# A change to a kernel

A Trainium2 kernel in Tile. Each change is traced through the code before it is run; then its result is given, and at the end why.

## The inputs

From the reference program:

~~~python
D_MODEL = 1024
BATCH = 1
SEQ = 256
DEPTH = 2
HEAD_DIM = 64
QBLK = 128
SPARSE_QCHUNK = 32
NEG_INF = -1e30
EPS = 1e-6
NSA_HEADS = 4
CMP_BLOCK = 32
CMP_STRIDE = 16
CMP_HIDDEN = 256
SEL_BLOCK = 64
SEL_TOPK = 8
NSA_WINDOW = 512
FORCE_BONUS = 1e4
SWA_HEADS = 4
SWA_KV_HEADS = 2
SWA_WINDOW = 128
MOBA_HEADS = 4
MOBA_BLOCK = 256
MOBA_TOPK = 3
MLA_HEADS = 4
MLA_Q_RANK = 384
MLA_KV_RANK = 128
MLA_NOPE = 64
MLA_ROPE = 32
MLA_V = 64
ROPE_THETA = 10000.0
N_BRANCH = 4
BRANCH_WIDTH = 256
N_GROUPS = 4
EXPERTS_PER_GROUP = 8
N_EXPERTS = N_GROUPS * EXPERTS_PER_GROUP
TOPK_IN_GROUP = 2
D_EXPERT = 256
MOE_BLOCK = 128
QK_NSA_Q = 0
QK_NSA_KC = 1
QK_NSA_KS = 2
QK_NSA_KW = 3
QK_SWA_Q = 4
QK_SWA_K = 5
QK_MOBA_Q = 6
QK_MOBA_K = 7
QK_MLA_Q = 8
QK_MLA_K = 9
N_QK = 10
D_IN = sum(IN_SIZES)
kernel_name = 'hybrid_nsa_swa_moba_mla_hmoe_trunk'
_drawn_inputs = setup_inputs
def setup_inputs(seed: int = 0) -> dict:
    key = jax.random.key(seed)
    ks = jax.random.split(key, 24)
    f32 = jnp.float32
    L = DEPTH
    D = D_MODEL
    def nrm(k, shape, fan_in, s=1.0):
        return (s * fan_in ** -0.5) * jax.random.normal(k, shape, f32)
    def gain(k, shape):
        return 1.0 + 0.05 * jax.random.normal(k, shape, f32)
    return {
        'x': jax.random.normal(ks[0], (BATCH, SEQ, D), f32),
        'c': jax.random.normal(ks[1], (BATCH, D), f32),
        'w_ada': nrm(ks[2], (L, D, 6 * D), D, 0.5),
        'b_ada': 0.02 * jax.random.normal(ks[3], (L, 6 * D), f32),
        'norm_gain': gain(ks[4], (L, 2, D)),
        'w_in': nrm(ks[5], (L, D, D_IN), D),
        'qk_gain': gain(ks[6], (L, N_QK, HEAD_DIM)),
        'cmp_pe': 0.02 * jax.random.normal(ks[7], (L, 2, CMP_BLOCK, HEAD_DIM), f32),
        'cmp_w1': nrm(ks[8], (L, 2, CMP_BLOCK * HEAD_DIM, CMP_HIDDEN), CMP_BLOCK * HEAD_DIM),
        'cmp_w2': nrm(ks[9], (L, 2, CMP_HIDDEN, HEAD_DIM), CMP_HIDDEN),
        'swa_sinks': jax.random.normal(ks[10], (L, SWA_HEADS), f32),
        'lat_gain_q': gain(ks[11], (L, MLA_Q_RANK)),
        'lat_gain_kv': gain(ks[12], (L, MLA_KV_RANK)),
        'rope_gain': gain(ks[13], (L, 2, MLA_ROPE)),
        'w_uq': nrm(ks[14], (L, MLA_Q_RANK, MLA_HEADS * (MLA_NOPE + MLA_ROPE)), MLA_Q_RANK),
        'w_ukv': nrm(ks[15], (L, MLA_KV_RANK, MLA_HEADS * (MLA_NOPE + MLA_V)), MLA_KV_RANK),
        'w_branch': nrm(ks[16], (L, N_BRANCH, BRANCH_WIDTH, D), BRANCH_WIDTH),
        'w_out': nrm(ks[17], (L, D, D), D),
        'w_coarse': nrm(ks[18], (L, D, N_GROUPS), D),
        'b_coarse': 0.01 * jax.random.normal(ks[19], (L, N_GROUPS), f32),
        'w_fine': nrm(ks[20], (L, D, N_EXPERTS), D),
        'b_fine': 0.01 * jax.random.normal(ks[21], (L, N_EXPERTS), f32),
        'w13': nrm(ks[22], (L, N_EXPERTS, D, 2 * D_EXPERT), D),
        'w2': nrm(ks[23], (L, N_EXPERTS, D_EXPERT, D), D_EXPERT),
    }
def setup_inputs(seed=0):
    import zlib
    import numpy as np
    out = dict(_drawn_inputs(seed))
    spreads = {}
    factors = {'qk_gain': 5.55,
     'cmp_pe': 8.0,
     'swa_sinks': 14.029,
     'lat_gain_q': 8.0,
     'lat_gain_kv': 6.852,
     'rope_gain': 7.624,
     'b_coarse': 7.047,
     'b_fine': 8.0}
    for name, (base, spread) in spreads.items():
        noise = np.random.default_rng([zlib.crc32(name.encode()), seed]).standard_normal(out[name].shape)
        drawn = base * np.exp(spread * noise) if base else spread * noise
        out[name] = jnp.asarray(drawn.astype(out[name].dtype))
    for name, factor in factors.items():
        out[name] = (out[name] * factor).astype(out[name].dtype)
    return out
~~~

## The kernel

This version passes the check below. Parts that the changes do not touch are left out, as marked.

~~~python
import math
from contextlib import ExitStack
import concourse.bass as bass
import concourse.tile as tile
from concourse import mybir
from concourse.bass import ds
from concourse._compat import with_exitstack
FT = mybir.dt.float32
FR = mybir.dt.float32r
BF = mybir.dt.bfloat16
I32 = mybir.dt.int32
U32 = mybir.dt.uint32
# ... lines 13 to 18 left out
NE, DE = 32, 256
# ... lines 20 to 25 left out
C_ID, C_IOTA, C_EI, C_SL, C_TABLES, C_TRI, C_N = 0, 128, 192, 224, 230, 1190, 1318
# ... lines 27 to 107 left out
class Clock:
# ... lines 109 to 123 left out
    def ready(self, a):
        lo, hi = self.span(a)
        return max([t for x, y, t, _ in self.parts.get(a.tensor.name, ()) if x < hi and y > lo], default=0.0)
# ... lines 127 to 135 left out
    def free(self, name):
        return max([self.used.get(name, 0.0)] + [u for _, _, _, u in self.parts.get(name, ())])
# ... lines 138 to 167 left out
            sbuf = all(a.tensor.name[:2] not in ("at", "mm") for a in [out] + ins)
# ... lines 169 to 172 left out
    def note(self, e, name, args, kw):
# ... lines 174 to 182 left out
        for a in outs:
            lo, hi = self.span(a)
            s = max([s, self.used.get(a.tensor.name, 0.0)] + [u for x, y, _, u in self.parts.get(a.tensor.name, ())
# ... lines 186 to 213 left out
def kernel_body(ctx, tc, x_in, c_in, w_ada, b_ada, norm_gain, w_in, qk_gain, cmp_pe, cmp_w1, cmp_w2,
                      swa_sinks, lat_gain_q, lat_gain_kv, rope_gain, w_uq, w_ukv, w_branch, w_out,
                      w_coarse, b_coarse, w_fine, b_fine, w13, w2, consts, out):
    nc = tc.nc
    M = Clock()
    V, A, G, T = (Engine(M, e, g) for e, g in zip("VAGP", (nc.vector, nc.scalar, nc.gpsimd, nc.tensor)))
    SL = _slopes()
    cst = ctx.enter_context(tc.tile_pool(name="cst", bufs=1))
    sb = ctx.enter_context(tc.tile_pool(name="sb", bufs=1))
# ... lines 223 to 233 left out
    def at(shape, dt=FT):
        t = ps.tile(shape, dt, name="at", tag="at", bufs=4)
        M.tile("at", 4, t.tensor.name)
# ... lines 237 to 241 left out
    plan, tiles, free = [], {}, {"ring": NRING, "pg": 0}
# ... lines 243 to 245 left out
    hold = [None]
    def advance():
        while nxt[0] < len(plan) and plan[nxt[0]][0] != hold[0]:
            key, dmas, tag = plan[nxt[0]]
            if tag == "any":
                tag = "ring" if free["ring"] or free["pg"] < 2 else "pg"
            m = 2 if tag == "pg" and len(dmas[0]) == 5 else 1
            if free[tag] < m:
                return
            free[tag] -= m
            if tag == "ring":
                t = [T_("ring", [128, 2048])]
            else:
                t = [pg([128, 1024]) for _ in range(m)]
            if len(t) == 1 and len(dmas[0]) == 5:
                dmas = [(0, 2048, dmas[0][2], dmas[0][4])]
            for i, d in enumerate(dmas):
                o0, o1, n, src = d[:4]
                d = t[0][:, o0:o1] if m == 1 else t[i]
                nc.sync.dma_start(d.rearrange("p (k n) -> p k n", n=n) if n else d, src)
            tiles[key] = t[0] if m == 1 else t
            M.t["D"] = max([M.t["D"]] + [M.free(a.tensor.name) for a in t]) + (1.5 if tag == "pg" and m == 1 else 2.9)
            for a in t:
                M.known(a, M.t["D"] + 2.0)
            nxt[0] += 1
    def done(key):
# ... lines 272 to 276 left out
        advance()
# ... lines 278 to 286 left out
    def plan_key(key):
        kind, l = key[0], key[1]
        if kind == "ada":
            _, _, g, k = key
            two(key, 1024, w_ada, (l * D + k * 256) * 6 * D + g * 1024, 6 * D, "ring" if g < 2 else "any")
        elif kind == "in":
            _, _, c, hf = key
# ... lines 294 to 299 left out
        elif kind == "cmp":
            _, _, i, hf = key
            unit(key, (0, 2048, 256, dap(cmp_w1, ((l * 2 + i) * 2048 + hf * 1024) * 256,
                                         [[256, 128], [128 * 256, 8], [1, 256]])))
        elif kind == "mla":
            unit(key, (0, 1152, 384, dap(w_uq, l * 384 * 384, [[384, 128], [128 * 384, 3], [1, 384]])),
                 (1152, 1664, None, dap(w_ukv, l * 128 * 512, [[512, 128], [1, 512]])))
        elif kind == "br":
            two(key, 1024, w_branch, (l * 4 + key[2]) * 256 * D, D)
        elif kind == "out":
            _, _, n, hf = key
            two(key, 512, w_out, (l * D + hf * 512) * D + n * 512, D)
        elif kind == "w13":
            _, _, e, hf = key
            two(key, 1024, w13, ((l * NE + e) * D + hf * 512) * 512, 1024)
        else:
            _, _, e, k = key
            if e % 8 < LAST:
# ... lines 318 to 323 left out
    X = {}
    K = cst.tile([128, C_TABLES], FT, name="K")
# ... lines 326 to 329 left out
    def load_rows(l, eng):
        t = prow[l] = T_("smb", [R_N, 128])
        eng.dma_start(t[R_NORM:R_NORM + 16], dap(norm_gain, l * 2 * D, [[128, 16], [1, 128]]))
        eng.dma_start(t[R_QK:R_QK + 10].rearrange("p (a b) -> p a b", a=2),
                      dap(qk_gain, l * 640, [[64, 10], [0, 2], [1, 64]]))
        yield
        eng.dma_start(t[R_LQ:R_LQ + 3], dap(lat_gain_q, l * 384, [[128, 3], [1, 128]]))
        eng.dma_start(t[R_LKV:R_LKV + 1], dap(lat_gain_kv, l * 128, [[128, 1], [1, 128]]))
        yield
        eng.dma_start(t[R_PE:R_PE + 32], dap(cmp_pe, l * 4096, [[128, 32], [1, 128]]))
        yield
        for i in range(2):
            r = R_TWOS + 8 if i else R_B
            eng.dma_start(t[r:r + 16], dap(b_ada, (6 * l + 3 * i) * D, [[128, 16], [1, 128]]))
# ... lines 344 to 358 left out
    def load_rest():
# ... lines 360 to 370 left out
        for _ in load_rows(1, A):
            yield
        A.dma_start(tri_f, consts[:, C_TRI:C_TRI + 128])
    ID = K[:, C_ID:C_ID + 128]
    one = cst.tile([128, 1], FT, name="one")
    V.memset(one, 1.0)
    ones = one.to_broadcast([128, 128])
    prm, prs, mlg, nsink = [], [], [], []
    def params(l):
        p = mmb()[:, 0:R_N]
        T.transpose(p, prow[l], ID[0:R_N, 0:R_N])
# ... lines 382 to 384 left out
        for j in range(2):
            for h in range(2):
                T.matmul(p[64 * h:64 * h + 64, j], prow[l][:, j::2], ID[0:R_N, 0:R_N], start=True, stop=True)
# ... lines 388 to 396 left out
    def slopes(l):
        s = cst.tile([128, 6], FT, name=f"prs{l}")
        for b, r in enumerate((0, 4, 6)):
            V.tensor_tensor(s[:, 2 * b:2 * b + 2], K[:, C_SL + 2 * b:C_SL + 2 * b + 2],
                            prm[l][:, R_QK + r:R_QK + r + 1].to_broadcast([128, 2]), op=OP.mult)
# ... lines 402 to 431 left out
    def silu_c():
        c = at([128, 8])
        T.transpose(c, crow, ID[0:8, 0:8])
        th, u = sm(8), sm(8)
        A.activation(th, c, AF.Tanh, scale=0.5)
# ... lines 437 to 440 left out
    V.tensor_tensor(strips, ID[:, 0:64:32], ID[:, 64:128:32], op=OP.add)
    evens = cst.tile([128, 64], FT, name="evens")
    for i in range(2):
        V.tensor_tensor(evens[:, 32 * i:32 * i + 32], ID[:, 64 * i:64 * i + 32], ID[:, 64 * i + 32:64 * i + 64], op=OP.add)
    strips_b = cst.tile([128, 2], FT, name="strips_b")
    V.tensor_tensor(strips_b, strips, ID[:, 1:64:32], op=OP.add)
# ... lines 447 to 461 left out
    def strip_columns(r, rows, p=None, twos=False):
        p = at([128, 2, 4]) if p is None else p[:, 0:8].rearrange("p (j b) -> p j b", j=2)
        for b in range(4):
            T.matmul(p[:, :, b], by_twos(r, b) if twos else r[:, 128 * b:128 * b + 128], rows, start=True, stop=True)
        return p.rearrange("p j b -> p (j b)")
    def ada_pe(l, part):
        st = {}
        def mm(k):
            if k == 0:
                st["p"] = mmb()
            for j in range(4):
                kt = 2 * k + j // 2
                T.matmul(st["p"][32 * j:32 * j + 32], cs[:, kt:kt + 1].to_broadcast([128, 32]),
                         piece(("ada", l, part, k), 512 * j, 512), start=k == 0, stop=k == 3)
            done(("ada", l, part, k))
        def evac():
            st["r"] = T_("gt", [128, 512])
            A.activation(st["r"], st["p"], AF.Copy)
# ... lines 480 to 484 left out
        def rows(n):
# ... lines 486 to 488 left out
            T.matmul(p, strips_b[:, n:n + 1].to_broadcast([128, 128]), st["r"], start=True, stop=True)
            A.activation(MOD[l, "g2"][:, 512 * n:512 * n + 512], p, AF.Copy)
        u = [(None, lambda k=k: mm(k), ("ada", l, part, k), 0.9) for k in range(4)]
        u.append((None, evac, None, 0))
        return u + ([(None, lambda n=n: rows(n), None, 0) for n in range(2)] if part == 5 else [(None, cols, None, 0)])
    def ada_v(l, part, pool=False):
        st = {}
        def mul(k, i):
# ... lines 497 to 500 left out
            if pool:
                first = k == i == 0 and part != 2
                A.activation(a if first else w, w, AF.Copy, scale=c)
# ... lines 504 to 506 left out
            elif k == i == 0 and part != 2:
# ... lines 508 to 512 left out
        def sums():
            p = mmb()
            for n in range(2):
                T.matmul(p[64 * n:64 * n + 64], one.to_broadcast([128, 64]), st["a"][:, 512 * n:512 * n + 512], start=True,
                         stop=True)
            st["r"] = T_("gt", [128, 512])
            A.activation(st["r"], p, AF.Copy)
        def cols():
            put(l, part, strip_columns(st["r"], ID[:, 0:128:64], twos=part > 2))
        def rows():
            for n in range(2):
# ... lines 524 to 526 left out
                A.activation(a, p, AF.Copy, scale=0.5)
            MOD[l, "g1"] = st["a"]
        u = [(None, lambda k=k, i=i: mul(k, i), ("ada", l, part, k), 0) for k in range(4) for i in range(2)]
        return u + [(None, f, None, 0) for f in ((rows,) if part == 2 else (sums, cols))]
# ... lines 531 to 535 left out
    def router_bias(l):
        r = T_("smb", [128, 40])
        def products():
            t = T_("gt", [128, KT, 40])
            V.tensor_tensor(t, wr, MOD[l, "sh2"][:, :, None].to_broadcast([128, KT, 40]), op=OP.mult)
            V.tensor_reduce(r, t.rearrange("p k e -> p e k"), axis=AX.X, op=OP.add)
# ... lines 542 to 550 left out
    def rstd_of(ss, eng=None):
        s2 = sm(2)
        V.tensor_reduce(s2, ss.rearrange("p (s t) -> p t s", t=2), axis=AX.X, op=OP.add)
        return rsqrt(s2, 2, 1.0 / D, eng or V)
    def transpose_bank(src, q, twos=False):
        p = at([128, 2, 256])
        for i in range(2):
            for t in range(2):
                kt = 2 * q + i
                T.transpose(p[:, i, 128 * t:128 * t + 128],
                            by_twos(src[t], kt) if twos else src[t][:, 128 * kt:128 * kt + 128], ID)
        return p
    XT = {}
    def norms(l):
        H["ss"] = sm(4)
        for n in range(2):
            for t in range(2):
                square_sum(H["ss"], t, n, X[t][:, 512 * n:512 * n + 512])
        XT["rs"] = rstd_of(H["ss"])
        XT["d"] = T_("gt", [128, 2, 128])
        for t in range(2):
            V.tensor_scalar(XT["d"][:, t], ID, XT["rs"][:, t:t + 1], None, op0=OP.mult)
    def norm_row():
# ... lines 574 to 577 left out
        A.activation(XT["r"], p[:, 0:256], AF.Copy)
    def turn(n):
        for q in (2 * n, 2 * n + 1):
            XT[q] = transpose_bank(X, q)
    def split(hi, lo, src, eng=None):
        A.activation(hi, src, AF.Copy)
# ... lines 584 to 610 left out
    def chunk_fin(c):
        lo, n = CH[c]
        def f(p):
            for t in range(2):
                for a, b, to, at_ in DEST:
# ... lines 616 to 626 left out
                    A.activation((VV[to] if to in VV else R[to])[:, t, k:k + j - i], src, AF.Copy)
# ... lines 628 to 631 left out
    def shift_row(l):
        p = mmb()
        for k in range(KT):
            j = k % 4
            w = tiles[("in", l, 0, k // 4)][:, j * 512:j * 512 + 512]
            T.matmul(p[32 * j:32 * j + 32], MOD[l, "sh1"][:, k:k + 1].to_broadcast([128, 32]), w, start=k < 4, stop=k > 3)
# ... lines 638 to 640 left out
        A.activation(r, p, AF.Copy)
        XT["sr"] = r
    def shift_rows():
        p = at([128, 512])
        T.matmul(p, four[:, 0:1].to_broadcast([128, 128]), XT["sr"], start=True, stop=True)
        XT["sr"] = XT["page"][:, 512:1024]
        A.activation(XT["sr"], p, AF.Copy)
# ... lines 648 to 656 left out
    def unnormed(l, kt):
        hi, lo = (H[i][kt // 4][:, kt % 4] for i in ("uh", "ul"))
        a = MOD[l, "A1"][:, kt:kt + 1]
        A.activation(hi, XT[kt // 2][:, kt % 2], AF.Copy, scale=a)
# ... lines 661 to 666 left out
        A.activation(hi, g, AF.Identity, bias=b)
# ... lines 668 to 710 left out
    def out_units(l):
        st = {"w": {}}
        def mixed_t(f):
# ... lines 714 to 718 left out
            if f and not (SEQ and l in SEQ):
                for _ in range(P2):
                    REC[l].append("g")
                free["pg"] += P2
                advance()
# ... lines 724 to 729 left out
        def mm(f, k, c0, c1):
            if f == 0 and k == 0:
                st["acc", c0] = [mmb()[:, 0:c1 - c0], mmb()[:, 0:c1 - c0]]
            w = st["w"].pop((f, k, c0))[:, :, 0:c1 - c0]
            hi, lo = st["m", f]
            for t in range(2):
                for j, (a, b) in enumerate(((lo, 0), (hi, 0), (hi, 1))):
                    T.matmul(st["acc", c0][t], a[:, k, 128 * t:128 * t + 128], w[:, b],
                             start=f == 0 and k == 0 and j == 0, stop=f == 1 and k == 3 and j == 2)
            if f == 1 and k == 3:
                residual1(l, c0, c1, st["acc", c0])
# ... lines 741 to 746 left out
    def prep(raw, n, groups):
# ... lines 748 to 753 left out
        V.tensor_reduce(ss.rearrange("p (t h) -> p t h", t=2), sq.rearrange("p t (h d) -> p t h d", d=64),
                        axis=AX.X, op=OP.add)
# ... lines 756 to 758 left out
        for col, heads, copies, dst in groups:
            h0 = col // 64
            for t in range(2):
                o = xn[:, t, dst:dst + 64 * heads * copies].rearrange("p (h c d) -> p h c d", c=copies, d=64)
                i = r4[:, t, h0:h0 + heads, None, :].to_broadcast([128, heads, copies, 64])
                s = y[:, t, h0:h0 + heads, None, None].to_broadcast([128, heads, copies, 64])
# ... lines 765 to 767 left out
    def pairs(xn, col, n, dst, gain):
        p = at([128, 2, 256])
        for i in range(n):
            for t in range(2):
                T.transpose(p[:, i, 128 * t:128 * t + 128], xn[:, t, col + 128 * i:col + 128 * i + 128], ID)
# ... lines 773 to 777 left out
    def scores(qf, kf, i):
        p = [at([128, 384]) for _ in range(2)]
# ... lines 780 to 794 left out
    def exps(s, m3, i, sinks):
# ... lines 796 to 798 left out
        if sinks is not None:
            V.tensor_tensor(m3, m3, sinks[1][:, None, 2 * i:2 * i + 2].to_broadcast([128, 2, 2]), op=OP.min)
            es = sm(4)
            G.tensor_tensor(es.rearrange("p (t e) -> p t e", t=2), m3,
                            sinks[0][:, None, 2 * i:2 * i + 2].to_broadcast([128, 2, 2]), op=OP.add)
# ... lines 804 to 812 left out
    def attend(qf, kf, vf, slopes, table, take, gate=None, sinks=None):
# ... lines 814 to 825 left out
        def s4(i, d):
            s, rc = d["s"], d["rc"]
            for e in range(2):
                for c0, c1, t in ((0, 128, 0), (128, 384, 1)):
                    A.activation(s[:, e, c0:c1], s[:, e, c0:c1], AF.Copy, scale=rc[:, 2 * t + e:2 * t + e + 1])
        def s5(i, d):
            s = d["s"]
            d["p"] = at([128, 2, 256]), at([128, 2, 128])
            for e in range(2):
                for b in range(2):
                    T.transpose(d["p"][0][:, e, 128 * b:128 * b + 128], s[:, e, 128 * b:128 * b + 128], ID)
            for e in range(2):
                T.transpose(d["p"][1][:, e], s[:, e, 256:384], ID)
        def s6(i, d):
            pt = pg([128, 768])
            d["pa"], d["pb"] = pt[:, 0:512].rearrange("p (e c) -> p e c", e=2), pt[:, 512:768].rearrange("p (e c) -> p e c", e=2)
            A.activation(d["pa"], d["p"][0], AF.Copy)
            A.activation(d["pb"], d["p"][1], AF.Copy)
# ... lines 844 to 867 left out
    def bc(r8):
        return r8.rearrange("p (t h) -> p t h", t=2)[:, :, :, None].to_broadcast([128, 2, 4, 32])
# ... lines 870 to 881 left out
    def g_nsa(l):
# ... lines 883 to 886 left out
        for t in range(2):
            G.tensor_copy(kv[:, t].rearrange("p (i c d) -> p i c d", i=2, c=2),
                          raw[:, t, 256:384].rearrange("p (i d) -> p i d", i=2)[:, :, None, :]
                          .to_broadcast([128, 2, 2, 64]))
# ... lines 891 to 898 left out
        for i in range(2):
            for t in range(2):
                T.transpose(p[:, i, 128 * t:128 * t + 128], kv[:, t, 128 * i:128 * i + 128], ID)
# ... lines 902 to 911 left out
        yield [compressed(l, kT2, qT, gg, oa),
               attend(lambda h: half(qT, h), lambda h: half(kT, h, 0), lambda h, k: VV["A"][:, k, 0:64],
                      SL[0], C_DM, lambda i, o: A.activation(ob[:, i], o, AF.Copy), gate=gg[:, 1])]
# ... lines 915 to 922 left out
    def compressed(l, kT2, qT, gg, oa):
        X = pg([128, 2, 16, 32])
        G.memset(X[:, :, :, 15:32], 0.0)
        for i in range(2):
# ... lines 927 to 929 left out
            V.tensor_tensor(X[:, i, :, 0:15], win, pe[:, :, None].to_broadcast([128, 16, 15]), op=OP.add)
# ... lines 931 to 934 left out
        for j in range(0, 16, 2):
            for i in range(2):
                for n in range(2):
                    w = tiles[("cmp", l, i, j // 8)][:, (j % 8 + n) * 256:(j % 8 + n) * 256 + 256]
                    T.matmul(hid[64 * i + 32 * n:64 * i + 32 * n + 32], X[:, i, j + n], w, start=j == 0, stop=j == 14)
# ... lines 940 to 946 left out
        A.activation(hs, hid, AF.Copy)
# ... lines 948 to 955 left out
        A.activation(th, p, AF.Tanh, scale=0.5)
# ... lines 957 to 983 left out
        V.tensor_reduce(ss[0:32], sq, axis=AX.X, op=OP.add)
# ... lines 985 to 989 left out
        T.transpose(p, kc.rearrange("p a b -> p (a b)"), ID[0:32, 0:32])
# ... lines 991 to 1003 left out
        V.tensor_tensor(s, p, cm[:, :, None, :].to_broadcast([128, 2, 4, 32]), op=OP.add)
        held[0] -= 1
        m = sm(8)
        V.tensor_reduce(m.rearrange("p (t h) -> p t h", t=2), s, axis=AX.X, op=OP.min)
# ... lines 1008 to 1011 left out
        V.tensor_tensor(s, s, vi[:, :, None, :].to_broadcast([128, 2, 4, 32]), op=OP.mult)
        su = sm(8)
        V.tensor_reduce(su.rearrange("p (t h) -> p t h", t=2), s, axis=AX.X, op=OP.add)
# ... lines 1015 to 1023 left out
        for t in range(2):
            T.transpose(p[:, t], s[:, t].rearrange("p h n -> p (h n)"), ID)
        yield
        A.activation(pc, p, AF.Copy)
# ... lines 1028 to 1035 left out
        A.activation(oa, o2, AF.Copy)
# ... lines 1037 to 1070 left out
    def g_mla(l):
# ... lines 1072 to 1093 left out
        for i in range(2):
            p = at([128, 2, 256])
            for j in range(2):
                for t in range(2):
                    c = 256 * i + 128 * j
                    T.transpose(p[:, j, 128 * t:128 * t + 128], xn[:, t, c:c + 128], ID)
# ... lines 1100 to 1107 left out
        for t in range(2):
# ... lines 1109 to 1113 left out
            A.activation(q[:, t], p, AF.Copy)
            A.activation(kv[:, t], p2, AF.Copy)
# ... lines 1116 to 1126 left out
        V.tensor_reduce(s3[:, 0], sq4[:, :, :, 0:64], axis=AX.X, op=OP.add)
        V.tensor_reduce(s3[:, 1], sq4[:, :, :, 64:96], axis=AX.X, op=OP.add)
# ... lines 1129 to 1131 left out
        V.tensor_reduce(s3[:, 2], sk, axis=AX.X, op=OP.add)
# ... lines 1133 to 1136 left out
        f = [pg([128, 2, 4, 96]) for _ in range(2)]
        V.tensor_tensor(rot[:, :, 0:4], q4[:, :, :, 64:96], y[:, 1, :, :, None].to_broadcast([128, 2, 4, 32]),
                        op=OP.mult)
        for t in range(2):
            G.tensor_tensor(rot[:, t, 0:4], rot[:, t, 0:4], rgains[:, l, 0, None, :].to_broadcast([128, 4, 32]),
                            op=OP.mult)
            G.tensor_tensor(rot[:, t, 4], rot[:, t, 4], rgains[:, l, 1], op=OP.mult)
        V.tensor_tensor(f[0][:, :, :, 0:64], q4[:, :, :, 0:64], y[:, 0, :, :, None].to_broadcast([128, 2, 4, 64]),
                        op=OP.mult)
        V.tensor_tensor(f[1][:, :, :, 0:64], kv4[:, :, :, 0:64], y[:, 2, :, :, None].to_broadcast([128, 2, 4, 64]),
                        op=OP.mult)
        yield
        for t in range(2):
            co = H["tab"][:, C_COS + 16 * t:C_COS + 16 * t + 16][:, None, :].to_broadcast([128, 5, 16])
            si = H["tab"][:, C_SIN + 16 * t:C_SIN + 16 * t + 16][:, None, :].to_broadcast([128, 5, 16])
# ... lines 1152 to 1161 left out
        V.tensor_copy(f[1][:, :, :, 64:96], ro[:, :, 4:5].to_broadcast([128, 2, 4, 32]))
        yield 1
        qk = []
        for i in range(2):
            for hp in range(2):
                p = at([96, 2, 256])
                for j in range(2):
                    for t in range(2):
                        T.transpose(p[:, j, 128 * t:128 * t + 128], f[i][:, t, 2 * hp + j], ID)
# ... lines 1171 to 1188 left out
    held = [0]
# ... lines 1190 to 1195 left out
    def fill_list(l):
# ... lines 1197 to 1206 left out
        for o in ORDER.split():
            if o[0] == "c":
                base += gemm_units(l, int(o[1]), CH[int(o[1])][1], chunk_fin(int(o[1])))
            elif o[0] == "g":
# ... lines 1211 to 1222 left out
        if l == 0:
            rest = load_rest()
            side = [(None, lambda: next(rest, None), None, 0)] * LOADN
# ... lines 1226 to 1260 left out
    def expert(p, b, s):
        return p + 16 * b + 8 * s
    LAST = NE // 4 - 1
    def plan_all():
# ... lines 1265 to 1271 left out
        for l in range(DEPTH):
# ... lines 1273 to 1283 left out
            for p in range(NE // 4):
                for b in range(2):
                    for hf in range(2):
                        for s in range(2):
                            add(("w13", l, expert(p, b, s), hf))
                for i in range(2):
                    for j in range(2):
                        for s in range(2):
                            add(("w2", l, expert(p, i, s), j) if p < LAST else ("w2", l, expert(p, j, s), i))
# ... lines 1293 to 1295 left out
    def mixers(l):
        fill, side, limit, _ = fills[l]
# ... lines 1298 to 1358 left out
        for i in ("uh", "ul"):
            H[i] = [pg([128, 4, 256], FR) for _ in range(2)]
# ... lines 1361 to 1366 left out
        def act(c):
            if c == "A":
                ada0.pop(0)[1]()
            elif c == "r":
                norm_row()
            elif c == "q":
                norms(l)
            elif c == "w":
                shift_row(l)
            elif c == "b":
                shift_rows()
            elif c == "e":
                first_end()
            elif c == "u":
                turned_.append(UN[len(turned_)])
                unnormed(l, turned_[-1])
            elif c == ".":
                normed_.append(len(normed_))
                late.pop(0)()
            else:
                if "N" not in flags:
                    for i in ("hh", "hl"):
                        H[i] = [pg([128, 4, 256], FR) for _ in range(2)]
# ... lines 1390 to 1443 left out
        H["mixed"] = [pg([128, D]) for _ in range(2)]
        while pos["m"] < len(fill) or streams:
# ... lines 1446 to 1451 left out
            due, _, st = min(ready) if ready else (0.0, 0, None)
            if st and (w is None or due <= max(now, w)):
# ... lines 1454 to 1457 left out
                r = next(st[2], "end")
                if r == -1:
                    R_.pop()
                if r == "end":
# ... lines 1462 to 1468 left out
                    if not streams:
                        for _ in range(P1):
                            rec("g")
                        free["pg"] += P1
                        advance()
                elif isinstance(r, list):
# ... lines 1475 to 1478 left out
                elif r == -1:
# ... lines 1480 to 1483 left out
            elif w is None:
                if not aside(True):
                    assert False, (fill[pos["m"]], streams, side[pos["side"]:pos["side"] + 1], held)
            elif not aside(False):
                rec("f")
                step()
        for _ in range(P3):
# ... lines 1491 to 1493 left out
        advance()
    def replay(l, streams, fill, side, pos, limit, splits, step, rec, act, can, may, normed_):
        live = {st[4]: st for st in streams}
        def turn_of(c):
            if c == "g":
                rec(c)
                free["pg"] += 1
                advance()
# ... lines 1502 to 1506 left out
            if c == "f":
# ... lines 1508 to 1515 left out
                elif m[0] is None:
                    if m[2] is not None and m[2] not in tiles or held[0] > 3:
                        return False
                elif pos["s"] <= pos["m"]:
# ... lines 1520 to 1533 left out
            if c in "AruwbeNq.":
# ... lines 1535 to 1538 left out
                if c == "." and len(normed_) == KT:
                    H["mixed"] = [pg([128, D]) for _ in range(2)]
# ... lines 1541 to 1547 left out
            r = next(st[2], "end")
# ... lines 1549 to 1558 left out
            elif isinstance(r, list):
# ... lines 1560 to 1576 left out
    def residual1(l, c0, c1, acc):
        if c0 == 0:
            H["ss"] = sm(6)
        for t in range(2):
            m = T_("gt", [128, 512])[:, 0:c1 - c0]
            V.tensor_tensor(m, acc[t], MOD[l, "g1"][:, c0:c1], op=OP.mult)
            V.tensor_tensor(X[t][:, c0:c1], X[t][:, c0:c1], m, op=OP.add)
        for t in range(2):
            square_sum(H["ss"], t, (c0 > 0) + (c0 > 512), X[t][:, c0:c1])
    def router_part(l, q):
        if q == 0:
            H["h2"] = [pg([128, 4, 256]) for _ in range(2)]
            H["lg"] = [at([128, 40]), at([128, 40])]
        a, h2 = MOD[l, "A2"], H["h2"][q // 2]
        p = transpose_bank(X, q, True)
        for i in range(2):
            kt = 2 * q + i
            if q != 1:
                A.activation(h2[:, kt % 4], p[:, i], AF.Copy, scale=a[:, kt:kt + 1])
# ... lines 1596 to 1606 left out
    one_b = cst.tile([128, 1], BF, name="one_b")
    V.memset(one_b, 1.0)
    all1 = one_b.to_broadcast([128, 128])
    def strips_of(v):
        return v.rearrange("p t (h s u) -> p t h u s", h=2, s=2)
    def route(l, rs, lo):
# ... lines 1613 to 1626 left out
        V.tensor_tensor(ng, ei[:, None, 0:4].to_broadcast([128, 2, 4]), gi[:, :, None].to_broadcast([128, 2, 4]),
# ... lines 1628 to 1630 left out
        V.scalar_tensor_tensor(lm4, ng[:, :, :, None].to_broadcast([128, 2, 4, 8]), -1e30, lf, op0=OP.mult, op1=OP.add)
# ... lines 1632 to 1636 left out
        V.tensor_tensor(o12, ei[:, None, None, :].to_broadcast([128, 2, 2, 32]),
                        fi3[:, :, :, None].to_broadcast([128, 2, 2, 32]), op=OP.is_equal)
        oh = T_("smb", [128, 2, 16], BF)
        o4 = o12.rearrange("p t i (h s u) -> p t u s (i h)", h=2, s=2)
        for t in range(2):
            V.tensor_reduce(oh[:, t].rearrange("p (u s) -> p u s", s=2), o4[:, t], axis=AX.X, op=OP.max)
        p, tot = at([128, 2, 16]), at([128, 16])
        T.matmul(p[:, 0], tri, oh[:, 0], start=True, stop=True)
        T.matmul(p[:, 1], all1, oh[:, 0], start=True, stop=False)
        T.matmul(p[:, 1], tri, oh[:, 1], start=False, stop=True)
        for t in range(2):
            T.matmul(tot, all1, oh[:, t], start=t == 0, stop=t == 1)
        lo(0)
        ec, e2, den, w1 = T_("sm", [128, 2, 4]), sm(2), sm(2), sm(4)
        G.tensor_tensor(ec, L[:, :, 0:4], mc[:, :, 0:1].to_broadcast([128, 2, 4]), op=OP.subtract)
# ... lines 1652 to 1657 left out
        def most():
            V.tensor_reduce(cm[0:1], tot[0:1].rearrange("p (a b) -> p a b", b=2), axis=AX.X, op=OP.max)
        def further():
# ... lines 1661 to 1664 left out
            V.tensor_reduce(nr[0:1, 8:9], nr[0:1, 0:8], axis=AX.X, op=OP.max)
            V.tensor_copy(NRt, nr[0:1])
        def weights():
            V.tensor_reduce(den, ec, axis=AX.X, op=OP.add)
# ... lines 1669 to 1676 left out
            V.tensor_tensor(o12, o12, w3[:, :, :, None].to_broadcast([128, 2, 2, 32]), op=OP.mult)
            ws = T_("smb", [128, 2, 16])
            for t in range(2):
                V.tensor_reduce(ws[:, t].rearrange("p (u s) -> p u s", s=2), o4[:, t], axis=AX.X, op=OP.add)
# ... lines 1681 to 1683 left out
    def selection(rks, n):
        page = pg([128, 1024], FR)
        sel = page[:, 0:128 * n].rearrange("p (t e s) -> p t e s", t=2, e=n)
        for t in range(2):
            V.tensor_tensor(sel[:, t], iota[:, None, :].to_broadcast([128, n, 64]),
                            rks[:, t, :, None].to_broadcast([128, n, 64]), op=OP.is_equal)
        return sel, page[:, 512:512 + 128 * n].rearrange("p (i t) -> p i t", t=256)
    def selection_t(sel, st, n):
        p = at([128, n // 2, 256])
        for i in range(n // 2):
            for t in range(2):
                T.transpose(p[:, i, 128 * t:128 * t + 128],
                            sel[:, t, 2 * i:2 * i + 2].rearrange("p e s -> p (e s)").bitcast(FT), ID)
        A.activation(st, p, AF.Copy)
    def slot_weights(sel, ws, n):
# ... lines 1699 to 1705 left out
        for e in range(2):
            r = slice(64 * e, 64 * e + 64)
            V.tensor_reduce(w[r], p[r, :, 0:2, e], axis=AX.X, op=OP.add)
# ... lines 1709 to 1729 left out
    def first_half(p, m):
        t = T_("gt", [128, 512])
        A.activation(t, p, AF.Copy, scale=m)
        return t
    def swiglu(p, t, m):
        for c in (slice(0, 256), slice(256, 512)):
            V.scalar_tensor_tensor(t[:, c], p[:, c], m[1], t[:, c], op0=OP.mult, op1=OP.add)
        th = T_("gt", [128, 256])
        A.activation(th, t[:, 0:256], AF.Tanh, scale=0.5)
        V.scalar_tensor_tensor(th, th, 1.0, t[:, 0:256], op0=OP.add, op1=OP.mult)
        g = T_("gt", [128, 2, 256])
        for b in range(2):
            V.scalar_tensor_tensor(g[:, b], th, m[b], t[:, 256:512], op0=OP.mult, op1=OP.mult)
        return g
    def hidden_t(g):
        p = at([128, 2, 2, 128])
        for b in range(2):
            for k in range(2):
                T.transpose(p[:, b, k], g[:, b, 128 * k:128 * k + 128], ID)
        t = T_("gt", [128, 2, 2, 128])
        for b in range(2):
            A.activation(t[:, b], p[:, b], AF.Copy)
        return t
    def weighted(p, w, gate, cols=(slice(0, 512),)):
        g = T_("gt", [128, 512])
        y = pg([128, 2, 512], FR)
        for c in cols:
            V.scalar_tensor_tensor(g[:, c], p[:, c], w, gate[:, c], op0=OP.mult, op1=OP.mult)
        for c in cols:
            split(y[:, 0, c], y[:, 1, c], g[:, c])
        return y
    def scatter(acc, st, y, n, last=False, c=slice(0, 512)):
        for t in range(2):
            for j in range(2):
                T.matmul(acc[t][n][:, c], st[:, 128 * t:128 * t + 128], y[:, j, c], start=False, stop=last and j == 1,
                         skip_group_check=c.start > 0)
    def more_rounds(l, acc):
        tot = nc.values_load(NRt[0:1, 8:9], min_val=0, max_val=3)
        with tc.If(tot > 0):
            with tc.For_i(0, NE // 4) as pi:
                rks = T_("sm", [128, 2, 2])
                V.tensor_copy(rks, rk[:, :, ds(2 * pi, 2)])
                wsl = T_("sm", [128, 2, 3, 2], FR)
                V.tensor_copy(wsl, W[:, :, :, ds(2 * pi, 2)])
                rounds = nc.values_load(NRt[0:1, ds(pi, 1)], min_val=0, max_val=3)
                with tc.For_i(0, rounds):
                    V.tensor_scalar(rks, rks, float(-CAP), None, op0=OP.add)
                    sel, st = selection(rks, 2)
                    selection_t(sel, st, 2)
                    w, m = slot_weights(sel, wsl, 2)
                    xg = [pg([128, 4, 128]) for _ in range(2)]
                    for q in range(4):
                        gather_bank(l, sel, 2, q, xg, V)
                    ms, t1 = [m[:, b] for b in range(2)], None
                    for b in range(2):
                        p = at([128, 512])
                        for k in range(KT):
                            for e in range(2):
                                t = T_("gt", [128, 512])
                                G.dma_start(t, w13[l, ds(pi + (16 * b + 8 * e), 1),
                                                    256 * (k // 2) + k % 2:256 * (k // 2) + 256:2, :]
                                                  .rearrange("a p n -> p (a n)"))
                                T.matmul(p[64 * e:64 * e + 64], xg[k // 4][:, k % 4, 64 * e:64 * e + 64], t, start=k == 0,
                                         stop=k == KT - 1)
                        if b == 0:
                            t1 = first_half(p, ms[0])
                    gT = hidden_t(swiglu(p, t1, ms))
                    for n in range(2):
                        p = at([128, 512])
                        for b in range(2):
                            for k in range(2):
                                for e in range(2):
                                    t = T_("gt", [128, 512])
                                    G.dma_start(t, w2[l, ds(pi + (16 * b + 8 * e), 1), 128 * k:128 * k + 128,
                                                      512 * n:512 * n + 512].rearrange("a p n -> p (a n)"))
                                    T.matmul(p[64 * e:64 * e + 64], gT[:, b, k, 64 * e:64 * e + 64], t,
                                             start=b == 0 and k == 0, stop=b == 1 and k == 1)
                        y = weighted(p, w, MOD[l, "g2"][:, 512 * n:512 * n + 512])
                        for t in range(2):
                            for j in range(2):
                                T.matmul(acc[t][n], st[:, 0, 128 * t:128 * t + 128], y[:, j], start=False, stop=False)
    def experts(l):
        units = ada_pe(l, 5)
        def filler(n):
            for _ in range(n):
                units.pop(0)[1]()
        acc = {}
        def seeds(t):
            acc[t] = [mmb(), mmb()]
            for n in range(2):
                T.matmul(acc[t][n], ID, X[t][:, 512 * n:512 * n + 512], start=True, stop=False)
        filler(1)
        mm = router_part(l, 3)
        seeds(0)
        rs = rstd_of(H["ss"])
        for i in ("hh", "hl"):
            H[i] = [pg([128, D], FR) for _ in range(2)]
        def lo(q):
            for t in range(2):
                c = slice(256 * q, 256 * q + 256)
                V.scalar_tensor_tensor(H["hl"][t][:, c], X[t][:, c], rs[:, t:t + 1], H["hh"][t][:, c], op0=OP.mult,
                                       op1=OP.subtract)
        for h in range(2):
            for t in range(2):
                c = slice(512 * h, 512 * h + 512)
                A.activation(H["hh"][t][:, c], X[t][:, c], AF.Copy, scale=rs[:, t:t + 1])
        mm()
        filler(4)
        most, further, weights = route(l, rs, lo)
        seeds(1)
        NP = NE // 4
        SEL, ST, SW, SM, XG = {}, {}, {}, {}, {}
        def prep_sel(q):
            SEL[q], ST[q] = selection(rk[:, :, 4 * q:4 * q + 4], 4)
            XG[q] = [pg([128, 4, 256]) for _ in range(2)]
        def prep_t(q):
            selection_t(SEL[q], ST[q], 4)
            SW[q], SM[q] = slot_weights(SEL[q], W[:, :, :, 4 * q:4 * q + 4], 4)
        def prep_g(q, b, eng=None):
            gather_bank(l, SEL[q], 4, b, XG[q], eng or (V if b % 2 else A))
        def first(p, b):
            q, i = divmod(p, 2)
            h = at([128, 512])
            for k in range(KT):
                for e in range(2):
                    key = "w13", l, expert(p, b, e), k // 4
                    c = 128 * i + 64 * e
                    T.matmul(h[64 * e:64 * e + 64], XG[q][k // 4][:, k % 4, c:c + 64], piece(key, (k % 4) * 512, 512),
                             start=k == 0, stop=k == KT - 1)
                if k % 4 == 3:
                    for e in range(2):
                        done(("w13", l, expert(p, b, e), k // 4))
            return h
        def masks(p):
            return [SM[p // 2][:, b, p % 2:p % 2 + 1] for b in range(2)]
        def second(p, gT):
            ys = [at([128, 512]) for _ in range(2)]
            for b in range(2):
                for n in range(2):
                    for k in range(2):
                        for e in range(2):
                            w = tiles[("w2", l, expert(p, b, e), k)]
                            T.matmul(ys[n][64 * e:64 * e + 64], gT[:, b, k, 64 * e:64 * e + 64],
                                     w[:, 512 * n:512 * n + 512], start=b == 0 and k == 0, stop=b == 1 and k == 1)
                    if b:
                        ys[n] = weighted(ys[n], SW[p // 2][:, p % 2:p % 2 + 1], MOD[l, "g2"][:, 512 * n:512 * n + 512])
                for k in range(2):
                    for e in range(2):
                        done(("w2", l, expert(p, b, e), k))
            return ys
        halves = slice(0, 256), slice(256, 512)
        def residual2(n, c):
            d = slice(512 * n + c.start, 512 * n + c.stop)
            V.tensor_copy(X[0][:, d], acc[0][n][:, c])
            A.activation(X[1][:, d], acc[1][n][:, c], AF.Copy)
            if l == DEPTH - 1:
                for t, eng in enumerate((nc.sync, A)):
                    eng.dma_start(dap(out, t * 128 * D + d.start, [[D, 128], [1, d.stop - d.start]]), X[t][:, d])
        def second_last(p, gT):
            i = p % 2
            st, w, g2 = ST[p // 2][:, i], SW[p // 2][:, i:i + 1], MOD[l, "g2"]
            for t in range(2):
                X[t] = pg([128, D])
            y = [at([128, 512]) for _ in range(2)]
            def products(n, b):
                for k in range(2):
                    for e in range(2):
                        c = tiles[("w2", l, expert(p, b, e), n)]
                        T.matmul(y[n][64 * e:64 * e + 64], gT[:, b, k, 64 * e:64 * e + 64], c[:, 512 * k:512 * k + 512],
                                 start=b == 0 and k == 0, stop=b == 1 and k == 1)
                for e in range(2):
                    done(("w2", l, expert(p, b, e), n))
            products(0, 0)
            products(0, 1)
            y0 = weighted(y[0], w, g2[:, 0:512])
            products(1, 0)
            scatter(acc, st, y0, 0, True)
            products(1, 1)
            residual2(0, slice(0, 512))
            y1 = weighted(y[1], w, g2[:, 512:1024], halves)
            if l + 1 < DEPTH:
                turn(0)
            for c in halves:
                scatter(acc, st, y1, 1, True, c)
                residual2(1, c)
                if l + 1 < DEPTH:
                    q = 2 + c.start // 256
                    XT[q] = transpose_bank(X, q)
        prep_sel(0)
        most()
        for i in range(1, 4):
            lo(i)
        free["pg"] += P4[l]
        advance()
        for b in range(4):
            prep_g(0, b, V if b > 1 else A)
        further()
        weights()
        ys = None
        for p in range(NP):
            q, i = divmod(p, 2)
            nxt = q + 1 < NP // 2
            if p == LAST - 1:
                hold[0] = ("w13", l, expert(LAST, 1, 0), 0)
            elif p == LAST:
                more_rounds(l, acc)
                hold[0] = None
                advance()
            if nxt and i == 0:
                prep_sel(q + 1)
            if l + 1 < DEPTH and p == 2:
                load_weights(l + 1)
                load_cw2(l + 1)
            if l + 1 < DEPTH and p == NP - 1:
                tables()
            h = first(p, 0)
            if p == 0:
                prep_t(0)
            h = first_half(h, masks(p)[0])
            g = swiglu(first(p, 1), h, masks(p))
            if p == 0:
                filler(2)
            if p:
                for n in range(2):
                    scatter(acc, ST[(p - 1) // 2][:, (p - 1) % 2], ys[n], n)
            if nxt:
                prep_g(q + 1, 3 * i)
            gT = hidden_t(g)
            if nxt and i == 0:
                prep_g(q + 1, 1)
                prep_g(q + 1, 2)
            elif nxt:
                prep_t(q + 1)
            if p < LAST:
                ys = second(p, gT)
        second_last(LAST, gT)
    plan_all()
    rows = load_rows(0, A)
    free["ring"] -= NRING
    for _ in rows:
        pass
    for i in range(NRING):
        free["ring"] += 1
        advance()
        if i == XRING:
            for t in range(2):
                X[t] = pg([128, D])
                nc.sync.dma_start(X[t], dap(x_in, t * 128 * D, [[D, 128], [1, D]]))
    silu_c()
    for k, u in enumerate(ada_pe(0, 1)):
        if k == 3:
            params(0)
        u[1]()
    turn(0)
    turn(1)
    for l in range(STOP):
        mixers(l)
        experts(l)
_INS = ['x', 'c', 'w_ada', 'b_ada', 'norm_gain', 'w_in', 'qk_gain', 'cmp_pe', 'cmp_w1', 'cmp_w2', 'swa_sinks',
        'lat_gain_q', 'lat_gain_kv', 'rope_gain', 'w_uq', 'w_ukv', 'w_branch', 'w_out', 'w_coarse', 'b_coarse',
        'w_fine', 'b_fine', 'w13', 'w2']
_OUT = ((1, S, D), 'float32')
def kernel(**inputs):
    import numpy as _np
    import concourse.bacc as _bacc
    import concourse.tile as _tile
    from concourse import mybir as _mybir
    from concourse.bass_utils import run_bass_kernel_spmd as _run
    nc = _bacc.Bacc("TRN2", target_bir_lowering=False, num_devices=1)
    arrays, args = {}, []
    for name in _INS:
        a = _np.ascontiguousarray(inputs[name])
        arrays[f"in_{name}_dram"] = a
        args.append(nc.dram_tensor(f"in_{name}_dram", a.shape, _mybir.dt.from_np(a.dtype), kind="ExternalInput").ap())
    k = shape_constants()
    arrays["in_consts_dram"] = k
    args.append(nc.dram_tensor("in_consts_dram", k.shape, _mybir.dt.from_np(k.dtype), kind="ExternalInput").ap())
    args.append(nc.dram_tensor("out_0_dram", _OUT[0], _mybir.dt.from_np(_np.dtype(_OUT[1])),
                               kind="ExternalOutput").ap())
    with _tile.TileContext(nc) as tc:
        kernel_body(tc, *args)
    r = _run(nc, [arrays], core_ids=[0])
    return r.results[0]["out_0_dram"]
~~~

## The check

Each version is built for the chip and then run in the instruction-level simulator with its race detector on. The run must end, and the outputs must be finite and agree with the reference within bounds. A version can fail by a data race, a semaphore race, a deadlock, NaN or inf, wrong values, a read of memory that it has not written, or a refusal by the build. The simulator fills memory that was never written with NaN and refuses most reads of bytes that still belong to an earlier tile. Tile gives a tile its slot at its first write; tiles of one tag take their slots in the order in which the code first writes them, while other ready work may be reordered; a deadlock over slots is found when the kernel is built. The race detector takes semaphore waits and drains, with what follows from them, as order. Queue order serves between TensorE's matmuls and transposes, except in the row-tile case below; on another engine it does not order a compute instruction's write after an earlier compute instruction's read, whatever the distance. It also counts as data races, when nothing orders them, two engines on one PSUM bank and 32-partition quadrant, reads included; two matmuls from different row tiles of one tiling mode into one bank and quadrant; and two Pool instructions in which different Q7 cores both read or both write the same 16 partitions, the cores being counted from each operand's start partition. A wait on an engine's compute instruction covers its earlier compute instructions. Most reads of SBUF or PSUM bytes last written under another tensor's name are refused, padding included.

## Change 1, to the kernel above

~~~diff
--- before.py
+++ after.py
@@ -1930,11 +1930,7 @@
             q, i = divmod(p, 2)
             nxt = q + 1 < NP // 2
             if p == LAST - 1:
-                hold[0] = ("w13", l, expert(LAST, 1, 0), 0)
-            elif p == LAST:
-                more_rounds(l, acc)
-                hold[0] = None
-                advance()
+                hold[0] = ("in", l + 1, 0, 0)
             if nxt and i == 0:
                 prep_sel(q + 1)
             if l + 1 < DEPTH and p == 2:
@@ -1946,6 +1942,10 @@
             if p == 0:
                 prep_t(0)
             h = first_half(h, masks(p)[0])
+            if p == LAST:
+                more_rounds(l, acc)
+                hold[0] = None
+                advance()
             g = swiglu(first(p, 1), h, masks(p))
             if p == 0:
                 filler(2)
@@ -1964,10 +1964,8 @@
                 ys = second(p, gT)
         second_last(LAST, gT)
     plan_all()
-    rows = load_rows(0, A)
+    rows = load_rows(0, nc.sync)
     free["ring"] -= NRING
-    for _ in rows:
-        pass
     for i in range(NRING):
         free["ring"] += 1
         advance()
@@ -1975,9 +1973,12 @@
             for t in range(2):
                 X[t] = pg([128, D])
                 nc.sync.dma_start(X[t], dap(x_in, t * 128 * D, [[D, 128], [1, D]]))
+        if i:
+            next(rows, None)
+            next(rows, None)
     silu_c()
     for k, u in enumerate(ada_pe(0, 1)):
-        if k == 3:
+        if k == 4:
             params(0)
         u[1]()
     turn(0)
~~~

### Trace

1. The diff, hunk by hunk.
 - `hold[0]` at `p == LAST - 1` becomes `("in", l + 1, 0, 0)`. It was the first w13 key of the second pair of experts of the last group. Touches the weight plan and tags `ring` and `pg`.
 - `more_rounds(l, acc)`, `hold[0] = None` and `advance()` move from before `first(LAST, 0)` to after its `first_half`. Touches tags `gt`, `at`, `pg`, `sm` and the `acc` banks.
 - `load_rows(0, ...)` is issued from `nc.sync` and no longer drained before the loop. Touches `prow[0]` in tag `smb`.
 - Two `next(rows, None)` run in each trip with `i > 0`.
 - `params(0)` moves from `k == 3` to `k == 4`.

2. Key sequence near the hold. NE = 32, so LAST = 7 and NP = 8. `expert(p, b, s)` gives 7, 15, 23, 31 at p = 7. `plan_all` adds eight w13 entries for p = 7 (b, hf, s) and then eight w2 entries. The old key was `("w13", l, 23, 0)`, the fifth of the eight. The new hold lets all sixteen through and stops at the next layer's first `in` key. For l = 1 no key has layer 2, so the hold matches nothing and the plan simply ends. The loop condition `nxt[0] < len(plan)` closes that.

3. Question: can the plan hang because a piece is not loaded before it is read? `first(7, 0)` now runs while the hold is set. It needs keys 7 and 15, both halves, all before the new hold key. `first(7, 1)` needs keys 23 and 31, also before it. The hold is cleared after `more_rounds` and `advance()` follows. No needed weight lies behind the hold. Closed by the order of the `add` lines.

4. PSUM at the new place. `first(7, 0)` fills `h = at([128, 512])`, and `first_half` reads it with `A.activation(t, p, AF.Copy, scale=m)` into a `gt` tile before the `tc.If`. The `at` tile is therefore dead when `more_rounds` asks for its own. The ys of p = 6 were already turned into pages by `weighted`, so they hold no bank either. Four `at` slots remain for `selection_t`, `slot_weights`, `gather_bank` and the matmul tiles, as at the old place. The four `acc` tiles come from `mmb()`, not from `at`.

5. Accumulation. The matmuls of `more_rounds` into `acc[t][n]` have `start=False, stop=False`. The seeds set `start=True` earlier and the closing scatter with `last=True` is later. PSUM sums are opened by the seed alone; the Trainium skill's PSUM page says a matmul without `first_mm` adds where the bit is set. `first(7, 0)` starts groups only in `at` tiles, which are separate banks. The moved block adds the same terms at another place in the sum. No wrong values follow.

6. `gt` slots. The result `h` of `first_half` now lives across the whole conditional block and is read afterwards by `swiglu(first(p, 1), h, masks(p))`. Inside the block the peak is `t1`, `th` and `g` together, then g with gT, then gT with one weight load `t` or the g of `weighted`. With `h` outside that is about four [128, 512] tiles. The ordinary path already has `t`, `th` and `g` together. The number of `gt` slots is on left-out lines, so four against the limit cannot be settled. Each inner tile has its last reader inside the same trip, and only one slot is pinned. No cycle is visible in the printed lines.

7. `pg` slots. Live at p = 7 before the block, among others: the page holding SEL and ST of q = 3 (1), XG[3] (2), ys of p = 6 (2), and hh and hl (4). The block adds the selection page (1), xg (2) and one y at a time (1): 5 + 4 = 9 beside hh and hl. On an ordinary odd p the count is ST 1, XG 2, next selection 1, next XG 2, ys 2: 8. The old hold kept later weights out of their credit at this moment. The new one can let them occupy it.

8. The weights are still bounded: `if free[tag] < m: return` and `free[tag] -= m`. So step 7 needs, of the pages it names, one more than the ordinary peak when the weights' page credit is fully used. X and h2 pages are dead by then, since `seeds` and `lo` were their last readers. Whether the pages that the weights leave free cover these 13 depends on left-out constants. This is a possible deadlock at build, not one shown.

9. A related question: are weights loaded ahead waiting on something behind the block? A load is traced only after a `done` has returned credit in program order, so the readers that free its slot are already ahead of the `tc.If`. A full ring merely stays full; `more_rounds` takes no `ring` tile and loads its weights into `gt` from `G.dma_start`. No ring cycle.

10. Does the choice of tag for "any" keys matter later? `"ring" if free["ring"] or free["pg"] < 2 else "pg"` depends on credit at that moment. Filling earlier may swap some tiles between ring and pages, and `mixers(1)` may begin with a slightly different split. All readers go through `tiles[key]` or `piece`. `second_last` indexes `tiles[("w2", ...)]` as one tile; the layout for those keys is chosen on left-out lines. No printed line shows a fault.

11. Prologue rows. `load_rows` is a generator and its body begins only at the first `next`, at i = 1. Is it finished before `params(0)`? Three yields are visible, and the b_ada loop may add more on lines left out. Each trip takes two steps, so an NRING of 5 would give eight. XRING is a trip index within NRING. With a ring of ordinary depth the generator is exhausted; the exact numbers are not printed.

12. `prow[0]` is a Python entry set at the first step, well before `params(0)` reads `prow[l]`. The operation is `eng.dma_start`, legal from SP, and writes SBUF from DRAM rows with no cast visible, which the Trainium skill's DMA page allows on the hardware path. The tile's completion waits are generated from access history, so the transposing read on TensorE waits for every row DMA. No race.

13. `params(0)` at k = 4. `ada_pe(0, 1)` returns four `mm`, then `evac`, then `cols`: indices 0 to 5. At k = 4 the call comes before `evac`. The `mm` units use `cs` from `silu_c` and the weights; `evac` copies `st["p"]`. The first user of parameters is `cols` at k = 5. `params` takes two more `mmb()` tiles, while `st["p"]` is one bank and the expert accumulators do not yet exist. The order holds.

14. Engine hazards in the moved block: the neighbours on ACT and PE now follow `first_half`, and their accesses are to tracked tiles, so the waits are generated. No raw semaphore is in the diff.

15. Weighing. Nothing certain fails. The first possible fault is the page count of steps 7 and 8 during the build, then the extra `gt` slot of step 6, then an unfinished row generator. The riskiest new access is the read of `h` after the conditional block. It was written by `A.activation(t, p, AF.Copy, scale=m)` before the block, and its tile stays owned until `swiglu` reads it. The forecast is a pass, with a build-time deadlock over slots as the main alternative.

Verdict before the run: it passes the check (chance of passing: 66 in 100).

### Result

The version deadlocked.

~~~text
DeadlockException: Deadlock detected!
Tile gt_4460 (needed by I-4352, BassTileConditionalBlock from kernel.py::1768) is waiting for a slot of tag 'gt' (without tag= or offset=, a tile's tag is its name) of pool 'sb' (bufs=7); only 1 of that tag's slots is held (by gt_4336), but this control-flow block can't start until as many are free as its body uses.
If the tiles on a line above must be live at the same time, raise bufs= for their tag or give some of them another tag.
  line 2010, in kernel: with _tile.TileContext(nc) as tc:
~~~

## Trying a fix

The build stops at the conditional block. The line of gt_4460 gives tag gt 7 slots, only gt_4336 holding one, so the block's body needs all 7. Step 6 pinned one slot, that of "h = first_half(h, masks(p)[0])", but counted only tiles live together inside the body. The moved call "more_rounds(l, acc)" now stands between that write and its reader swiglu, which follows the block. The wait closes on itself. A repair can keep "h" outside gt. Leaving it in PSUM would hold an at slot over a body that also uses at. Columns 0 to 511 of the page behind SEL[3] are already spent by p = 7, while ST[3] keeps that page. The same pinning concerns pg: the two ys pages of p = 6 wait behind the block, though scatter can empty them first.

~~~diff
--- before.py
+++ after.py
@@ -1728,6 +1728,6 @@
             else:
                 A.activation(xg[kt // 4][:, kt % 4], p[:, i], AF.Identity, bias=b, scale=a)
-    def first_half(p, m):
-        t = T_("gt", [128, 512])
+    def first_half(p, m, t=None):
+        t = T_("gt", [128, 512]) if t is None else t
         A.activation(t, p, AF.Copy, scale=m)
         return t
@@ -1942,6 +1942,9 @@
             if p == 0:
                 prep_t(0)
-            h = first_half(h, masks(p)[0])
+            spent = SEL[q].rearrange("p t e s -> p (t e s)").bitcast(FT) if p == LAST else None
+            h = first_half(h, masks(p)[0], spent)
             if p == LAST:
+                for n in range(2):
+                    scatter(acc, ST[(p - 1) // 2][:, (p - 1) % 2], ys[n], n)
                 more_rounds(l, acc)
                 hold[0] = None
@@ -1950,5 +1953,5 @@
             if p == 0:
                 filler(2)
-            if p:
+            if 0 < p < LAST:
                 for n in range(2):
                     scatter(acc, ST[(p - 1) // 2][:, (p - 1) % 2], ys[n], n)
~~~

No gt tile crosses the block, so all 7 slots can be free. The spent half page adds no allocation, and the float32 view keeps the value unrounded. With both ys pages scattered first, seven named pages remain beside the five the body asks for: 12, the same as in second at p = 4. The risks are a page held by tables(), another tag that the first deadlock hid, and acceptance of a float32 write into a float32r page. A pass is likelier than not. Chance of passing: 73 in 100.

The patched version was refused by the build.

~~~text
DOES NOT COMPILE: [INTERNAL_ERROR] [NCC_INLA001] Unhandled exception with message: === BIR verification failed ===
Reason: Instruction output is consumed by FP32r matmult I-3962 but is not rounded to FP32r
Instruction: I-4336
Opcode: Activation
Instruction Source: (Activation: I-4336)Source Kernel "kernel:"File "kernel.py",line 211
Output index: 0
Argument AP:
Access Pattern: [[1024,128],[1,512]]
Offset: 0
Memory Location: {pg_3884}@SB<0,182272>(128x4096)#Internal DebugInfo: <pg_3884||[128, 1024]>
[cut]
~~~

### A second try, on top of the first

The run shows no slot deadlock any more, so the cause of the first try stands; its place for "h" was wrong. The message names I-4336, the Activation that writes 512 columns at offset 0 of pg_3884, and I-3962, an FP32r matmult that consumes that tile. In "selection", the page is float32r and "sel" sits at column 0, where "spent" was placed. The bitcast gives the write a float32 type, and the build rejects it although those matmuls are over. A repair needs held room in a tile of plain float32. XG[3][0] is one: "c = 128 * i + 64 * e" reads columns 0 to 127 of each k only at p = 6 and 128 to 255 at p = 7. Its free columns are four runs of 128, so "h" is parked there as three dimensions and copied into a gt tile after the block.

~~~diff
--- before.py
+++ after.py
@@ -1942,5 +1942,8 @@
             if p == 0:
                 prep_t(0)
-            spent = SEL[q].rearrange("p t e s -> p (t e s)").bitcast(FT) if p == LAST else None
+            spent = None
+            if p == LAST:
+                spent = XG[q][0][:, :, 0:128]
+                h = h.rearrange("p (k c) -> p k c", c=128)
             h = first_half(h, masks(p)[0], spent)
             if p == LAST:
@@ -1950,4 +1953,7 @@
                 hold[0] = None
                 advance()
+                back = T_("gt", [128, 512])
+                V.tensor_copy(back.rearrange("p (k c) -> p k c", c=128), h)
+                h = back
             g = swiglu(first(p, 1), h, masks(p))
             if p == 0:
~~~

The float32 page is read by the float32 matmuls of "first", so no rounding is demanded, and the parked columns are disjoint from those first(7, 1) reads. Nothing new is held across the block, whose slots the last build could grant; the gt tile is first written after it. The remaining risks are the prologue rows, whose count rests on left-out lines, the shape handling of the parked view, and faults that only the simulator shows, since no version has yet run there. Chance of passing: 77 in 100.

The patched version passed the check.

The pass shows that the block gets its slots when no `gt` tile is held over it, and that the parked view builds; that the one held tile was too many is what the first message says. The patched version was not run on a chip. The patch cures the fault and keeps the change. The early `scatter` gives up its place behind `first(7, 1)` and is not proven necessary. That `pg` pages default to float32 rests on left-out lines. "no version has yet run there" is false: the kernel before the change passed.

## Why change 1 failed

The rule comes from the message: for a tag whose tiles in the body are all first written there, as with `gt` here, a `tc.If` block starts only when as many slots are free as its body uses; and a tile whose last reader cannot be reordered ahead of the block, as with `h` here, cannot be released first. Before the change, every `gt` tile of p = 6, `gT` included, had its last reader traced ahead of the block.

The second refusal has its own rule: the output of an Activation, as here, that an FP32r matmul consumes must be rounded to FP32r. The build applied it to a float32 write into columns that those earlier matmuls had read, so spent columns of such a tile are no place for unrounded data.

On a chip. The build stops while the instructions are being ordered, so no program exists and nothing reaches a chip.

The trace in hindsight. Step 6 went wrong. It saw that `h` "now lives across the whole conditional block", then set a peak of "about four" live tiles against a slot count it could not see and closed on "only one slot is pinned. No cycle is visible". It assumed that the body could recycle slots around a pinned one, as straight-line code does. A `tc.If` is scheduled as one unit, so the demand to count was the body's tiles. One inner trip writes 32 w13 loads, 16 w2 loads, `t1`, `th`, `g`, the tile of `hidden_t` and two `g` of `weighted`: 54 in the printed lines, enough to take the whole of any small tag. The unseen slot count was not needed for that suspicion.

Steps 7 and 8 repeat the error for `pg`: they use a peak of four, while the printed body writes five pages (selection, two `xg`, two `y`). The patched version passes with the new hold in place, but it scatters the two ys pages first; the new hold without that early scatter is not settled by any run. Step 15 ranked the page count above `gt`, and called the read of `h` the riskiest new access, yet cleared it because its tile "stays owned"; that ownership closes the cycle.

Three smaller slips did not decide the result. Step 5 says that the block adds its terms "at another place in the sum", but in the change as traced the scatter of p = 6 follows `more_rounds`, as before, and `first(7, 0)` does not write `acc`, so the order in `acc` is unchanged. Step 8 names `seeds` and `lo` as the last readers of the h2 pages, but neither reads `H["h2"]`. Step 9 says that a load is traced only after a `done` has returned credit, but `free["pg"] += 1` in `replay` with the `advance()` behind it can trace loads too.

To carry over. When a `tc.If` block is moved between a tile's write and its last read, count the tiles of that tag that the body writes, not the peak live at once. The slots that the body uses and the tiles held across the block that the body does not use must together fit in the tag; if the body takes every slot, no other tile of the tag may stay live across the block.
